# A change to a kernel

A Trainium2 kernel in Tile. Each change is traced through the code before it is run; then its result is given, and at the end why.

## The inputs

From the reference program:

~~~python
D_MODEL = 1024
BATCH = 1
SEQ = 512
DEPTH = 2
CHUNK = 64
N_MIXERS = 2
N_CONV_LAYERS = (DEPTH + 1) // 2
N_SSD_LAYERS = DEPTH // 2
N_MOD = 6
EPS = 1e-6
SC_WIDTH = 3
M_EXPAND = 2
M_D_INNER = M_EXPAND * D_MODEL
M_HEAD_DIM = 64
M_N_HEADS = M_D_INNER // M_HEAD_DIM
M_N_GROUPS = 8
M_HEADS_PER_GROUP = M_N_HEADS // M_N_GROUPS
M_D_STATE = 128
M_CONV_WIDTH = 4
M_CONV_DIM = M_D_INNER + 2 * M_N_GROUPS * M_D_STATE
M_IN_DIM = M_D_INNER + M_CONV_DIM + M_N_HEADS
SSD_CHUNK = CHUNK
D_FF = -(-8 * D_MODEL // (3 * 256)) * 256
DEPTH_2 = 1
HEAD_DIM = 64
A_HEADS = 8
A_KV_HEADS = 2
A_WINDOW = 128
B_HEADS = 8
B_KV_GROUPS = 2
CMP_BLOCK = 32
CMP_STRIDE = 16
CMP_HIDDEN = 256
SLC_BLOCK = 64
SLC_TOPK = 16
NSA_WINDOW = 512
NUM_BUCKETS = 32
MAX_DISTANCE = 128
D_FF_2 = 2816
CONV_WIDTH = 3
Q_BLOCK = 128
NEG = -1e30
BIG = 1e30
A_Q_DIM = A_HEADS * HEAD_DIM
A_KV_DIM = A_KV_HEADS * HEAD_DIM
B_Q_DIM = B_HEADS * HEAD_DIM
B_KV_DIM = B_KV_GROUPS * HEAD_DIM
def setup_inputs(seed=0):
    out = dict(first_inputs(seed))
    for name, value in second_inputs(seed + 1).items():
        if name != "x":
            out[name + "_2"] = value
    return out
def setup_inputs(seed=0):
    import zlib
    import numpy as np
    out = dict(_drawn_inputs(seed))
    spreads = {}
    factors = {'m_conv_b': 7.031,
     'm_d': 3.149,
     'm_norm_g': 8.0,
     'norm_mix_2': 8.0,
     'attn_sinks_2': 64.0,
     'cmp_pos_k_2': 8.0,
     'cmp_pos_v_2': 11.042,
     'norm_ffn_2': 4.268,
     'conv_b_2': 8.0}
    for name, (base, spread) in spreads.items():
        noise = np.random.default_rng([zlib.crc32(name.encode()), seed]).standard_normal(out[name].shape)
        drawn = base * np.exp(spread * noise) if base else spread * noise
        out[name] = __import__('jax').numpy.asarray(drawn.astype(out[name].dtype))
    for name, factor in factors.items():
        out[name] = (out[name] * factor).astype(out[name].dtype)
    return out
~~~

## The kernel

This version passes the check below. Parts that the changes do not touch are left out, as marked.

~~~python
import math
from contextlib import ExitStack
import numpy as np
import concourse.bass as bass
import concourse.tile as tile
from concourse import mybir
from concourse._compat import with_exitstack
from concourse.masks import make_identity
import concourse._compat as _compat
def _warn_once_fixed(msg, *args, **kwargs):
    pass
_compat.warn_once_per_call_stack = _warn_once_fixed
_compat.log.warn_once_per_call_stack = _warn_once_fixed
try:
    import concourse.bass as _b
    _b.log.warn_once_per_call_stack = _warn_once_fixed
except Exception:
    pass
F32 = mybir.dt.float32
F32R = mybir.dt.float32r
BF16 = mybir.dt.bfloat16
AF = mybir.ActivationFunctionType
OP = mybir.AluOpType
PSUM = bass.MemoryType.PSUM
EPS = 1e-6
D = 1024
T = 512
FF = 2816
KD = 8
KF = 22
def dram(ap, off, pat):
    return bass.AP(tensor=ap.tensor, offset=ap.offset + off, ap=pat)
class WeightStream:
    def __init__(self, nc, pool, raw_bufs, split_bufs):
        self.nc, self.pool = nc, pool
        self.rb, self.sb = raw_bufs, split_bufs
        self.items, self.subs = [], []
        self.loaded = self.split = self.used = 0
    def add(self, loads, shape, subs):
        self.items.append({"loads": loads, "shape": shape, "raw": None})
        for s in subs:
            self.subs.append((len(self.items) - 1, s))
    def add_in(self, w, cols, kd=KD, group=128):
        n = sum(c for _, c in cols)
        row = w.shape[-1]
        loads, o = [], 0
        for c0, c in cols:
            loads.append(((slice(None), slice(o, o + c)), dram(w, c0, [[row, 128], [128 * row, kd], [1, c]])))
            o += c
        subs = [(slice(None), slice(j, min(j + group, n))) for j in range(0, n, group)]
        self.add(loads, [kd, n], subs)
    def add_out(self, w, half, k0, nk):
        row = w.shape[-1]
        src = dram(w, k0 * 128 * row + half * 512, [[row, 128], [128 * row, nk], [1, 512]])
        subs = [(slice(j, min(j + 2, nk)), slice(None)) for j in range(0, nk, 2)]
        self.add([((slice(None), slice(None)), src)], [nk, 512], subs)
    def _load(self, upto):
        while self.loaded < min(upto + 1, len(self.items)):
            it = self.items[self.loaded]
            a, b = it["shape"]
            raw = self.pool.tile([128, 2048], F32, name="wraw", bufs=self.rb)
            it["raw"] = raw[:, :a * b].rearrange("p (a b) -> p a b", b=b)
            for (sa, sb), src in it["loads"]:
                self.nc.sync.dma_start(it["raw"][:, sa, sb], src)
            self.loaded += 1
    def _split(self, upto):
        while self.split < min(upto + 1, len(self.subs)):
# ... lines 68 to 71 left out
            h = self.pool.tile([128, 1024], F32R, name="wh", bufs=self.sb)
            l = self.pool.tile([128, 1024], F32R, name="wl", bufs=self.sb)
            h = h[:, :a * b].rearrange("p (a b) -> p a b", b=b)
            l = l[:, :a * b].rearrange("p (a b) -> p a b", b=b)
            self.nc.scalar.activation(h, raw, AF.Copy)
            self.nc.vector.tensor_tensor(l, raw, h.bitcast(F32), OP.subtract)
            self.subs[self.split] = (i, (h, l))
# ... lines 79 to 82 left out
    def prefetch(self, n):
        self._split(self.used + n - 1)
    def get(self, ahead=None):
        k = self.used
        self.used += 1
        self._split(k + (self.sb - 1 if ahead is None else ahead))
        return self.subs[k][1]
@with_exitstack
def kernel_body(ctx: ExitStack, tc: tile.TileContext, I, out, stop=None):
    nc = tc.nc
    pe, act, dve, pool, sync = nc.tensor, nc.scalar, nc.vector, nc.gpsimd, nc.sync
    const = ctx.enter_context(tc.tile_pool(name="const", bufs=1))
    wpool = ctx.enter_context(tc.tile_pool(name="wpool", bufs=3))
    keep = ctx.enter_context(tc.tile_pool(name="keep", bufs=1))
    phase = {}
    dpool = ctx.enter_context(tc.tile_pool(name="dpool", bufs=1, space=bass.MemoryType.DRAM))
    ctx.enter_context(tc.manual_schedule())
    ws = WeightStream(nc, wpool, 2, 4)
    def ps(name="ps"):
        return phase["psum"][1].tile([128, 512], F32, name=name, bufs=phase["banks"][name])
    def open_pool(key, name, **kw):
        st = ExitStack()
        phase[key] = (st, st.enter_context(tc.tile_pool(name=name, bufs=1, **kw)))
    def open_psum(name, **banks):
        if "psum" in phase:
            close_pool("psum")
        phase["banks"] = banks
        open_pool("psum", name, space=PSUM)
    def close_pool(key):
        phase.pop(key)[0].close()
    def work(shape, name, bufs=1, dt=F32):
        return phase["work"][1].tile(shape, dt, name=name, bufs=bufs)
    def hidden():
        return phase["hid"][1].tile([128, T], F32, name="hid", bufs=phase["nhid"])
    def tmp(name="t512", bufs=None, n=512, dt=F32):
        return work([128, n], name, bufs or phase.get("ntmp", 4), dt)
    def col(name="c1", bufs=8, n=1):
        return keep.tile([128, n], F32, name=name, bufs=bufs)
    open_psum("psum0", ps=5, py=2, pf=1)
    ident = const.tile([128, 128], F32, name="ident")
    make_identity(nc, ident)
    ones = const.tile([128, 128], F32, name="ones")
    nc.gpsimd.memset(ones, 1.0)
    def plan():
        def outw(w, nk):
            for half in range(2):
                for k in range(0, nk, 4):
                    ws.add_out(w, half, k, min(4, nk - k))
        for j in range(4):
            for g in (1, 2, 0):
# ... lines 133 to 149 left out
        def cmp_w1(w, i):
            ws.add([((slice(None), slice(None)), dram(w, i * 512 * 256, [[256, 128], [128 * 256, 4], [1, 256]]))],
                   [4, 256], [(slice(None), slice(None))])
# ... lines 153 to 155 left out
        for c0, n in ((1536, 128), (1664, 128), (2048, 24), (768, 128)):
            cmp_w1(*next(stages))
            ws.add_in(w2, [(c0, n)])
            cmp_w1(*next(stages))
        for c0, n in ((896, 128), (1792, 256), (1024, 256)):
            ws.add_in(w2, [(c0, n)])
# ... lines 162 to 176 left out
    def columns(src, rows, name, where=const):
        dst = where.tile([128, rows], F32, name=name)
        parts = []
        for r0 in range(0, rows, 128):
            n = min(128, rows - r0)
            t = work([128, 128], "tcol", 9)
            pool.dma_start(t[:n], dram(src, r0 * 128, [[128, n], [1, 128]]))
            parts.append((r0, n, t))
        def rest():
            for r0, n, t in parts:
                p = ps()
                pe.transpose(p[:, :n], t[:n], ident[:n, :n])
                dve.tensor_copy(dst[:, r0:r0 + n], p[:, :n])
        return dst, rest
    open_pool("work", "w0")
    c_col = const.tile([128, 8], F32, name="c_col")
    t8 = work([8, 128], "t8")
    sync.dma_start(t8, dram(I["c"], 0, [[128, 8], [1, 128]]))
    p0 = ps()
    pe.transpose(p0[:, :8], t8, ident[:8, :8])
    act.activation(c_col, p0[:, :8], AF.Silu)
    mod = dpool.tile([24, 512], F32, name="mod")
    ada_ps = {}
    def ada_load(n, s, bufs, queue):
        t = work([128, 2048], "big", bufs)
        queue.dma_start(t.rearrange("p (k c) -> p k c", k=2),
                        dram(I["ada_w"], 2 * s * 128 * 12288 + n * D, [[12288, 128], [128 * 12288, 2], [1, D]]))
        return t
    ada_in = {}
    def ada_begin(n):
        i, s, k = n // 6, (n // 3) % 2, n % 3
        b = work([2, D], "ab")
        pool.memset(b, 1.0 if k == 1 else 0.0)
        sync.dma_start(b[:1], dram(I["ada_b"], n * D, [[D, 1], [1, D]]))
        g = None
        if k:
            g = work([128, 512], "yg", 4)[:64]
            pool.memset(g, 1.0)
            for q in range(2):
                sync.dma_start(g[32 * q:32 * q + 1, :], dram(I["norm_g"], (4 * i + 2 * s + k - 1) * D + q * 512, [[512, 1], [1, 512]]))
        ada_in[n] = b, g
    def ada_step(n, s, raw, tag="py"):
        if s == 0:
            ada_ps[n] = ps(tag)
            for q in range(2):
                pe.matmul(ada_ps[n][32 * q:32 * q + 32, :], ones[:2, :32], ada_in[n][0][:, 512 * q:512 * q + 512],
                          start=True, stop=False, tile_position=(0, 32 * q))
        for k in range(2):
            for q in range(2):
                z = 32 * (2 * k + q)
                pe.matmul(ada_ps[n][z:z + 32, :], c_col[:, 2 * s + k:2 * s + k + 1].to_broadcast([128, 32]),
                          raw[:, D * k + 512 * q:D * k + 512 * q + 512], start=(s == 0 and k == 1), stop=(s == 3),
                          tile_position=(0, z))
    def ada_end(n):
        g, p = ada_in.pop(n)[1], ada_ps.pop(n)
        o = work([128, 512], "yg", 4)[:64]
        act.activation(o, p[64:], AF.Copy)
        dve.tensor_tensor(o, o, p[:64], OP.add)
        if g is not None:
            dve.tensor_tensor(o, o, g, OP.mult)
        for q in range(2):
            sync.dma_start(mod[2 * n + q:2 * n + q + 1, :], o[32 * q:32 * q + 1, :])
        return o
    class Ada:
        def __init__(self, rows, bufs):
            self.todo = [(n, s) for n in rows for s in range(4)]
            self.bufs, self.ready = bufs, []
            ada_begin(rows[0])
            for _ in range(bufs):
                self.load()
        def load(self):
            n = len(self.ready)
            if n < len(self.todo):
                self.ready.append(ada_load(*self.todo[n], self.bufs, pool))
        def step(self):
            if self.todo:
                n, s = self.todo.pop(0)
                ada_step(n, s, self.ready.pop(0))
                self.load()
                if s == 3:
                    ada_end(n)
                    if self.todo:
                        ada_begin(n + 1)
    def row(name, n):
        t = work([128, D], name)
        pool.dma_start(t, dram(mod[0:1, 0:1], n * D, [[0, 128], [1, D]]))
        return t
    def bcast(name, src, off, n=D):
        t = work([128, n], name)
        pool.dma_start(t, dram(src, off, [[0, 128], [1, n]]))
        return t
    x = []
    saved = dpool.tile([T, D], F32, name="saved")
    def open_x(name, src):
        open_pool("x", name, side="right")
        x[:] = [phase["x"][1].tile([128, D + 1], F32, name=f"x{b}") for b in range(4)]
        for b in range(4):
            pool.memset(x[b][:, D:], 32.0 * math.sqrt(EPS))
            sync.dma_start(x[b][:, :D], dram(src, b * 128 * D, [[D, 128], [1, D]]))
    open_pool("early", "early", side="right")
    early = phase["early"][1]
    mhalf = const.tile([128, 8], F32, name="mhalf")
    pool.memset(mhalf, -0.5)
    def rsqrt(v, n=1):
        y = col(f"r{n}", 4, n)
        pool.tensor_tensor(y, v, mhalf[:, :n], OP.pow)
        return y
    def mean_square(src, n, name="ms"):
        m = col(name, 6)
        junk = work([128, D + 1], "junk", 1, BF16)
        act.activation(junk[:, :n], src, AF.Square, scale=1.0 / 32.0, accum_out=m)
        return m
    class Split:
        def __init__(self):
            self.h = [keep.tile([128, 4, T], F32R, name=f"xh{i}") for i in range(2)]
            self.l = [keep.tile([128, 4, T], F32R, name=f"xl{i}") for i in range(2)]
            self.first = []
        def H(self, kt):
            return self.h[kt // 4][:, kt % 4, :]
        def L(self, kt):
            return self.l[kt // 4][:, kt % 4, :]
    hx = {}
    def hrow(b):
        if "hrow" not in phase or b % 2 == 0:
            phase["hrow"] = work([128, 2, D], "big", phase["nbig"])
        return phase["hrow"][:, b % 2, :]
    def scale_rows(b, A):
        h = hx[b] = hrow(b)
        if len(A) == 1:
            dve.tensor_tensor(h, x[b][:, :D], A[0], OP.mult)
        else:
            for i in range(2):
                sl = slice(512 * i, 512 * i + 512)
                dve.tensor_tensor(h[:, sl], x[b][:, sl], A[i], OP.mult)
    def diagonal(r):
        d = work([128, 128], "diag", 2)
        dve.tensor_scalar(d, ident, r, None, op0=OP.mult)
        return d
    def turn(b, diag, B, X, tag):
        h = hx.pop(b)
        r = []
        for i in range(2):
            p = ps(tag)
            for k in range(4):
                kt = 4 * i + k
                o = p[:, k * 128:(k + 1) * 128]
                if B is not None:
                    lhsT, rhs = B(kt)
                    pe.matmul(o, lhsT, rhs, start=True, stop=False)
                pe.matmul(o, h[:, kt * 128:(kt + 1) * 128], diag, start=(B is None), stop=True)
            p3 = p.rearrange("p (k t) -> p k t", k=4)
            act.activation(X.h[i][:, :, b * 128:(b + 1) * 128], p3, AF.Copy)
            r.append(p3)
        return r
    def low(b, r, X):
        sl = slice(b * 128, (b + 1) * 128)
        for i in range(2):
            dve.tensor_tensor(X.l[i][:, :, sl], r[i], X.h[i][:, :, sl].bitcast(F32), OP.subtract)
    def shift_rows(n):
        t = work([8, 128], "shift")
        pool.dma_start(t, dram(mod[0:1, 0:1], n * D, [[128, 8], [1, 128]]))
        return lambda kt: (t, ident[:8, kt:kt + 1].to_broadcast([8, 128]))
    def gemm_in(X, w, p, n=128, nk=KD, o=0):
        wh, wl = w
        for kt in range(nk):
            a, b = wh[:, kt, o:o + n], wl[:, kt, o:o + n]
            pe.matmul(p[:n], a, X.H(kt), start=(kt == 0), stop=False)
            pe.matmul(p[:n], a, X.L(kt), start=False, stop=False)
            pe.matmul(p[:n], b, X.H(kt), start=False, stop=(kt == nk - 1))
        return p
    def gemm_half(X, w, p, n, half):
        wh, wl = w
        s = slice(256 * half, 256 * half + 256)
        for kt in range(KD):
            a, b = wh[:, kt, :n], wl[:, kt, :n]
            pe.matmul(p[:n, s], a, X.H(kt)[:, s], start=(kt == 0), stop=False)
            pe.matmul(p[:n, s], a, X.L(kt)[:, s], start=False, stop=False)
            pe.matmul(p[:n, s], b, X.H(kt)[:, s], start=False, stop=(kt == KD - 1))
    class First:
        def __init__(self, X, ns):
            self.X, self.ns, self.w, self.p = X, ns, [], []
        def begin(self, upto):
            while len(self.w) < min(upto, len(self.ns)):
                i = len(self.w)
                self.w.append(ws.get(len(self.ns) - 1 - i))
                self.p.append(ps())
                gemm_half(self.X, self.w[i], self.p[i], self.ns[i], 0)
        def end(self):
            for i, n in enumerate(self.ns):
                gemm_half(self.X, self.w[i], self.p[i], n, 1)
                if i < len(self.ns) - 1:
                    ws.prefetch(i + 1)
            self.X.first = list(zip(self.p, self.ns))
    def gx(X, n=128, tag="ps"):
        if X.first:
            p, m = X.first.pop(0)
            assert m == n
            return p
        return gemm_in(X, ws.get(), ps(tag), n=n)
    TAIL = 4
    class OutHalf:
        def __init__(self, hid, nk, half, bufs=5):
            self.hid, self.nk, self.half, self.bufs = hid, nk, half, bufs
            self.banks = None
            self.tail = TAIL if half else 2
            self.parts, self.W, self.k = {}, {}, 0
        def split(self, k):
            if k < self.nk and k not in self.parts:
                h = work([128, T], "hh", self.bufs, F32R)
                l = work([128, T], "hl", self.bufs, F32R)
                act.activation(h, self.hid[k], AF.Copy)
                dve.tensor_tensor(l, self.hid[k], h.bitcast(F32), OP.subtract)
                self.parts[k] = (h, l)
        def mm(self, k, b):
            if self.banks is None:
                self.banks = [ps(t) for t in (("py", "py", "pf", "ps") if self.half else ("ps",) * 4)]
            h, l = self.parts[k]
            wh, wl = self.W[k]
            s = slice(b * 128, (b + 1) * 128)
            pe.matmul(self.banks[b], h[:, s], wh, start=(k == 0), stop=False)
            pe.matmul(self.banks[b], h[:, s], wl, start=False, stop=False)
            pe.matmul(self.banks[b], l[:, s], wh, start=False, stop=(k == self.nk - 1))
        def weights(self, k):
            if k % 2 == 0:
                w = ws.get(2 if self.half and k > self.nk - self.tail else None)
                for j in range(2):
                    self.W[k + j] = (w[0][:, j, :], w[1][:, j, :])
        def early(self, upto, last=6):
            k = self.k
            while k < upto:
                self.split(k)
                if k + 1 < last:
                    self.split(k + 1)
                self.weights(k)
                for b in range(4):
                    self.mm(k, b)
                k += 1
            self.k = k
# ... lines 415 to 428 left out
    def sublayer_out(hid, nk, G, A, B, first=None, gain=None, save=False, begun=None):
        yg, ss, t, r1, ms, dg, tp = {}, {}, {}, {}, {}, {}, {}
        X = Split() if first else None
        F = First(X, first) if first else None
        def half_done(b, bank):
            if gain is not None:
                xb = x[b][:, :512]
                dve.scalar_tensor_tensor(xb, bank, gain, xb, op0=OP.mult, op1=OP.add)
                return
            m = mean_square(bank, 512)
            ss[b] = col("ss", 4)
            pool.tensor_scalar(ss[b], m, EPS, None, op0=OP.add)
            yg[b] = work([128, 512], "yg", 4)
            dve.tensor_tensor(yg[b], bank, G[:, :512], OP.mult)
        def stats(b, bank):
            if gain is not None:
                t[b] = bank
                return
            m = mean_square(bank, 512)
            t[b] = tmp()
            dve.tensor_tensor(t[b], bank, G[:, 512:], OP.mult)
            v = col("v1", 4)
            pool.tensor_tensor(v, m, ss[b], OP.add)
            r1[b] = rsqrt(v)
        def update(b):
            lo, hi = x[b][:, :512], x[b][:, 512:D]
            if gain is None:
                dve.scalar_tensor_tensor(lo, yg[b], r1[b], lo, op0=OP.mult, op1=OP.add)
            dve.scalar_tensor_tensor(hi, t[b], gain if gain is not None else r1[b], hi, op0=OP.mult, op1=OP.add)
            if save:
                pool.dma_start(saved[b * 128:(b + 1) * 128, :], x[b][:, :D])
            ms[b] = mean_square(x[b], D + 1)
        def normed(b):
            ms[b] = rsqrt(ms[b])
            if first:
                scale_rows(b, [A])
# ... lines 465 to 492 left out
    def finish_first(X, F, B, dg, tp, last_diag):
        if 1 not in tp:
            tp[1] = turn(1, dg[1], B, X, "ps")
            low(1, tp[1], X)
        F.begin(2)
        tp[2] = turn(2, dg[2], B, X, "py")
        low(2, tp[2], X)
        last_diag()
        F.begin(4)
        tp[3] = turn(3, dg[3], B, X, "py")
        low(3, tp[3], X)
        F.end()
    def conv(src, taps, bias):
        y = tmp()
        n = len(taps)
        act.activation(y, src, AF.Identity, bias=bias, scale=taps[-1])
        for d in range(1, n):
            dve.scalar_tensor_tensor(y[:, d:], src[:, :T - d], taps[n - 1 - d], y[:, d:], op0=OP.mult, op1=OP.add)
        return y
# ... lines 512 to 547 left out
    def ssd(X):
        wp = phase["work"][1]
        G, R, P = 8, 4, 64
# ... lines 551 to 567 left out
        S = [128, 4, 32]
        v, u, s, s2, q, dt = (work([128, 128], n) for n in ("dv", "du", "dte", "ds", "dq", "dt"))
        cs, dte, dec, csT = u, s, s2, dtT
        csd = dpool.tile([32, T], F32, name="csd")
        def b3(r):
            return r[:, None, :].to_broadcast(S)
        def r3(t):
            return t.rearrange("p (c h) -> p c h", c=4)
# ... lines 576 to 594 left out
        def sum_step():
            pc = ps()
            pe.matmul(pc[:, :128], upper, v, start=True, stop=True)
            pe.matmul(pc[:, 128:256], ones, v, start=True, stop=True)
            dve.tensor_copy(cs, pc[:, :128])
            dve.tensor_tensor(dte, pc[:, 128:256], cs, OP.subtract)
            act.activation(dte, dte, AF.Exp)
            act.activation(dec, pc[:, 128:256], AF.Exp)
            dve.tensor_tensor(dte, dte, dt, OP.mult)
        def row_step():
            pt = ps()
            for c in range(4):
                pe.matmul(pt[:32, 128 * c:128 * c + 128], v[:, 32 * c:32 * c + 32], upper, start=True, stop=True)
            act.activation(csT[:32], pt[:32], AF.Copy)
            pool.dma_start(csd, csT[:32])
            load_cs(0)
# ... lines 611 to 613 left out
        def gemm(n):
            banks[n] = gx(X, tag={4: "py", 5: "pf"}.get(n % 6, "ps"))
        def pre(g, i):
            f = (2 * g, 2 * g + 1, 16 + g, 24 + g)[i]
            st.setdefault(g, {})[f"y{i}"] = conv(banks.pop(6 * g + i), [mconv[:, 32 * k + f:32 * k + f + 1] for k in range(4)],
                                                 mconvb[:, f:f + 1])
        def fin(g, i):
            d = st[g]
            name = ("x0", "x1", "B", "C")[i]
            d[name] = work([128, T], "f" + name, 2 if i < 2 else 1)
            act.activation(d[name], d.pop(f"y{i}"), AF.Silu)
        def post(g, i):
            if i < 4:
                pre(g, i)
                fin(g, i)
            else:
                z = st[g][f"z{i - 4}"] = work([128, T], "z", 2)
                act.activation(z, banks.pop(6 * g + i), AF.Silu)
        def cut(c):
            return slice(128 * c, 128 * c + 128)
        def decays(g):
            d = st[g]
            csb = d["csb"]
            seg = d["seg"] = work([128, R, T], "seg")
            for h in range(R):
                for c in range(4):
                    k = 32 * c + 4 * g + h
                    dve.tensor_scalar(seg[:, h, cut(c)], csb[:, h, cut(c)], cs[:, k:k + 1], 0.0,
                                      op0=OP.subtract, op1=OP.min)
        def seg_exp(g):
            seg = st[g]["seg"]
            act.activation(seg, seg, AF.Exp)
        def ce_exp(g):
            d = st[g]
            csb = d["csb"]
            ce = d["ce"] = work([128, R, 384], "ce")
            act.activation(ce, csb[:, :, 128:], AF.Exp)
            load_cs(g + 1)
        def load_cs(g):
            if g < G:
                csb = st.setdefault(g, {})["csb"] = work([128, R, T], "csb")
                pool.dma_start(csb, dram(csd[0:1, 0:1], 4 * g * T, [[0, 128], [T, R], [1, T]]))
        def part1(g):
            d = st[g]
            p = ps()
            for c in range(4):
                pe.matmul(p[:, cut(c)], d["B"][:, cut(c)], d["C"][:, cut(c)], start=True, stop=True)
            mm = work([128, T], "mm", 2)
            dve.tensor_tensor(mm.rearrange("p (c t) -> p c t", c=4), p.rearrange("p (c t) -> p c t", c=4),
                              upper[:, None, :].to_broadcast([128, 4, 128]), OP.mult)
            dve.tensor_tensor(d["seg"], d["seg"], mm[:, None, :].to_broadcast([128, R, T]), OP.mult)
            dve.tensor_tensor(d["ce"], d["ce"],
                              d["C"][:, None, 128:].to_broadcast([128, R, 384]), OP.mult)
        def turn_b(g):
            d = st[g]
            p = ps()
            for c in range(3):
                pe.transpose(p[:, cut(c)], d["B"][:, cut(c)], ident)
            bt = d["bt"] = work([128, 384], "bt")
            act.activation(bt, p[:, :384], AF.Copy)
        def part2(g):
            d = st[g]
# ... lines 676 to 686 left out
        def part3(g):
# ... lines 688 to 691 left out
            for c in range(3):
                if c != 1:
                    p = ps()
                pp.append(p[:, 256 * (c % 2):256 * (c % 2) + 256])
                pe.matmul(pp[c], d["bt"][:, cut(c)], d["xde"][:, c, :], start=True, stop=True)
            for c in range(3):
                S1 = work([128, 256], "state", 3)
# ... lines 699 to 706 left out
        def part4(g, j):
            d = st[g]
            p = ps("py")
            for e in range(2):
                h = 2 * j + e
                for c in range(4):
                    o = p[64 * e:64 * e + 64, cut(c)]
                    pe.matmul(o, d["xdt"][:, c, 64 * h:64 * h + 64], d["seg"][:, h, cut(c)], start=True, stop=(c == 0),
                              tile_position=(0, 64 * e))
                    if c:
                        pe.matmul(o, d["S"][c][:, 64 * h:64 * h + 64], d["ce"][:, h, cut(c - 1)], start=False, stop=True,
                                  tile_position=(0, 64 * e))
            y = tmp()
# ... lines 720 to 725 left out
        def part5(g):
            d = st[g]
            p = ps("pf" if g == G - 1 else "ps")
            for c in range(4):
                for j in range(2):
                    pe.matmul(p[:, c:c + 1], d[f"sq{j}"][:, cut(c)], ones[:, :1], start=(j == 0), stop=(j == 1))
            v = col("v4", 2, 4)
            dve.tensor_scalar(v, p[:, :4], EPS, None, op0=OP.add)
            d["r"] = rsqrt(v, 4)
        def part6(g):
            d = st.pop(g)
            p = ps("pf" if g == G - 1 else "ps")
            for c in range(4):
                pe.matmul(p[:, cut(c)], d["r"][:, c:c + 1].to_broadcast([128, 128]), ident, start=True, stop=True)
            for j in range(2):
                h = hidden()
                f = 2 * g + j
                dve.scalar_tensor_tensor(h, d[f"z{j}"], mnorm[:, f:f + 1], p, op0=OP.mult, op1=OP.mult)
                hid.append(h)
        todo = {}
        def at(n, *fs):
            todo.setdefault(n, []).extend(fs)
        def do(f, *a):
            return lambda: f(*a)
# ... lines 750 to 777 left out
        out = OutHalf(hid, 2 * G, 0, 2)
        at(6 * G - 3, do(out.split, 0), do(out.split, 1))
        for n in range(6 * G):
            gemm(n)
            for f in todo.pop(n, []):
                f()
        out.early(1)
        part4(G - 1, 0)
        out.early(2)
        part4(G - 1, 1)
        out.early(3)
        part5(G - 1)
        out.early(4)
        part6(G - 1)
        out.early(6)
        return hid, out
    def bias_tables():
        oh = work([33, 2048], "onehot")
        pool.dma_start(oh, I["t5_onehot"])
        tab = work([33, 16], "tab")
        last = work([32, 8], "last")
        pool.memset(tab, -1e30)
        pool.dma_start(tab[:32], I["rel_bias_table_2"])
        pool.dma_start(last, dram(I["rel_bias_table_2"], 31 * 16 + 8, [[0, 32], [1, 8]]))
        dve.tensor_tensor(tab[:32, 8:], tab[:32, 8:], last, OP.subtract)
        for k in range(2):
            p = ps("pf")
            pe.matmul(p[:8, :384], tab[:, 8 * k:8 * k + 8], oh[:, 1024 + 512 * k:1024 + 512 * k + 384], start=True, stop=True)
            r = work([8, 384], "brow8", 2)
            act.activation(r, p[:8, :384], AF.Copy)
            pool.dma_start(bias_row[8 * k:8 * k + 8, :], r)
        pool.dma_start(bias_rep, dram(bias_row[0:1, 0:1], 0, [[0, 128], [384, 16], [1, 384]]))
        for s0 in range(0, 55, 28):
            p = ps("pf")
            n = min(28, 55 - s0)
            for s in range(s0, s0 + n):
                o = 512 - 16 * (s - 24) - 31
                pe.matmul(p[:, 8 * (s - s0):8 * (s - s0) + 8], oh[:, o:o + 128], tab[:, 8:], start=True, stop=True)
            act.activation(cmp_bias[:, :, s0:s0 + n].rearrange("p h s -> p s h"),
                           p[:, :8 * n].rearrange("p (s h) -> p s h", h=8), AF.Copy)
    def attention(X):
        att = phase["att"][1]
        yB = att.tile([128, 4, T], F32, name="yB")
        def near_bias(k):
            t = work([128, 8, 256], "bias")
            pool.dma_start(t, dram(bias_rep[0:1, 0:1, 0:1], 127 + 8 * k * 384, [[16 * 384 - 1, 128], [384, 8], [1, 256]]))
            return t
        bias = {"a": near_bias(0)}
        sink = work([128, 8], "sink")
        pool.dma_start(sink, dram(I["attn_sinks_2"], 0, [[0, 128], [1, 8]]))
        nsink = work([128, 8], "nsink")
        pool.tensor_scalar(nsink, sink, -1.0, None, op0=OP.mult)
        zero = work([128, 1], "zero")
        pool.memset(zero, 0.0)
        late = work([128, 1], "late")
        pool.memset(late, 1.0)
        pool.affine_select(late, late, pattern=[[0, 1]], compare_op=OP.is_ge, fill=0.0, base=-31, channel_multiplier=1)
        w2k = work([128, 2, 128], "w2k")
        w2v = work([128, 2, 64], "w2v")
        for e in range(2):
            pool.dma_start(w2k[:, :, 64 * e:64 * e + 64], dram(I["cmp_w2_k_2"], 0, [[64, 128], [64 * 128, 2], [1, 64]]))
        pool.dma_start(w2v, dram(I["cmp_w2_v_2"], 0, [[64, 128], [64 * 128, 2], [1, 64]]))
        val = {}
        def halves(e):
            return slice(64 * e, 64 * e + 64), slice(64 - 64 * e, 128 - 64 * e)
        def q_stack(p, g):
            r = []
            a, b = halves(g)
            for e in range(2):
                t = work([128, T], "qs", 8, F32R)
                o = halves(e)[0]
                act.activation(t[a], p[o], AF.Copy, scale=0.125)
                dve.scalar_tensor_tensor(t[b], p[o], 0.125, t[a].bitcast(F32), op0=OP.mult, op1=OP.subtract)
                r.append(t)
            return r
        def k_stack(p, n):
            l = work([128, T], f"kl{n}", 1, F32R)
            r = []
            for g in range(2):
                h = work([128, T], f"kh{n}", 2, F32R)
                a, b = halves(g)
                act.activation(h[a], p[a], AF.Copy)
                act.activation(h[b], p[a], AF.Copy)
                dve.tensor_tensor(l[a], p[a], h[a].bitcast(F32), OP.subtract)
                r.append((h, l))
            return r
        def qk(out, q, k, g, keys):
            a = halves(g)[0]
            pe.matmul(out, q, k[0][:, keys], start=True, stop=False)
            pe.matmul(out, q[a], k[1][a, keys], start=False, stop=True)
        def v_copy(p):
            t = tmp()
            act.activation(t, p, AF.Copy)
            return t
        def v_stack(t, n):
            q = ps()
            for c in range(4):
                pe.transpose(q[:, 128 * c:128 * c + 128], t[:, 128 * c:128 * c + 128], ident)
            v = work([128, 2, 4, 128], f"v{n}", 1, F32R)
            q4 = q.rearrange("p (c g e) -> p g c e", c=4, g=2)
            for g in range(2):
                act.activation(v[:, g, :, :64], q4[:, g], AF.Copy)
                dve.tensor_tensor(v[:, g, :, 64:], q4[:, g], v[:, g, :, :64].bitcast(F32), OP.subtract)
            return v
        def gemm_steps(out, n=128, X=X, nk=KD, w=None, o=0):
            wh, wl = w or ws.get(2)
            p = ps("pf")
            for kt in range(nk):
                a, b = wh[:, kt, o:o + n], wl[:, kt, o:o + n]
                pe.matmul(p[:n], a, X.H(kt), start=(kt == 0), stop=False)
                pe.matmul(p[:n], a, X.L(kt), start=False, stop=False)
                pe.matmul(p[:n], b, X.H(kt), start=False, stop=(kt == nk - 1))
                yield
            out.append(p)
        class Compress:
            def __init__(self, z, pos, key):
                self.z, self.pos, self.key = z, pos, key
                t = att.tile([128, T], F32, name="ga", bufs=8)
                u = att.tile([128, T], F32, name="ga", bufs=8)
                self.blk, self.u = t[:, :256], t[:, 256:]
                self.h, self.l = u[:, :256].bitcast(F32R), u[:, 256:].bitcast(F32R)
                self.prepare(0)
            def prepare(self, s):
                blk = self.blk.rearrange("p (m g c) -> p m g c", m=4, g=2)
                pool.memset(blk[:, :, :, 31:], 0.0)
                for g in range(2):
                    a = self.z[g][:, 8 * s:8 * s + 8]
                    a = bass.AP(tensor=a.tensor, offset=a.offset, ap=[list(a.ap[0]), [2, 4], [16, 31]])
                    dve.tensor_tensor(blk[:, :, g, :31], a, self.pos[:, 4 * s:4 * s + 4, None].to_broadcast([128, 4, 31]),
                                      OP.add)
                act.activation(self.h, self.blk, AF.Copy)
                dve.tensor_tensor(self.l, self.blk, self.h.bitcast(F32), OP.subtract)
            def stage(self, s):
# ... lines 911 to 924 left out
            def gelu(self, p):
                h, u = self.blk[:64], self.u[:64]
                act.activation(h, p, AF.Copy)
                act.activation(u, p, AF.Square)
                dve.tensor_scalar(u, u, 0.044715, 1.0, op0=OP.mult, op1=OP.add)
                dve.tensor_tensor(u, u, h, OP.mult)
                act.activation(u, u, AF.Tanh, scale=math.sqrt(2 / math.pi))
                dve.scalar_tensor_tensor(h, u, 1.0, h, op0=OP.add, op1=OP.mult)
            def hidden(self):
                p = ps()
                for j in range(2):
                    pe.transpose(p[:, 64 * j:64 * j + 64], self.blk[:64, 128 * j:128 * j + 128], ident[:64, :64])
                self.hT = self.u[:, :128]
                act.activation(self.hT, p[:, :128], AF.Copy, scale=0.5)
                later(2, self.out)
            def out(self):
                p, hT = ps(), self.hT
                if self.key == "kc":
# ... lines 943 to 946 left out
                    for g in range(2):
                        h = work([128, 32], f"kch{g}", 1, F32R)
                        c = slice(32 * g, 32 * g + 32)
                        act.activation(h, p[:, c], AF.Copy)
                        dve.tensor_tensor(l[:, c], p[:, c], h.bitcast(F32), OP.subtract)
                        r.append((h, l[:, c]))
# ... lines 953 to 959 left out
                pv = p[:32, :128].rearrange("p (g e) -> p g e", g=2)
                act.activation(vc[:, :, :64], pv, AF.Copy)
                dve.tensor_tensor(vc[:, :, 64:], pv, vc[:, :, :64].bitcast(F32), OP.subtract)
                val["vc"] = vc
        ga, gb, yA = [], [], []
        class Parts:
            def __init__(self, pairs):
                self.pairs = pairs
            def H(self, kt):
                return self.pairs[kt // 2][0][:, kt % 2, :]
            def L(self, kt):
                return self.pairs[kt // 2][1][:, kt % 2, :]
        def fillers():
            b = []
            def wait(key, n):
                while done[key] < n:
                    yield "unit"
            cmp = []
            for key, pos in (("kc", pos_k), ("vc", pos_v)):
                yield from gemm_steps(b)
                p = b.pop()
                z = []
                for g in range(2):
                    t = att.tile([128, T], F32, name="ga", bufs=8)
# ... lines 984 to 988 left out
            def k_sel():
                yield from gemm_steps(b)
                val["ks"] = k_stack(b.pop(), 1)
            def v_sel():
                yield from gemm_steps(b)
                t = v_copy(b.pop())
                later(3, lambda: val.__setitem__("vs", v_stack(t, 1)))
# ... lines 996 to 999 left out
                def turned():
                    p = ps()
                    for c in range(4):
                        pe.transpose(p[:, 24 * c:24 * c + 24], t[:24, 128 * c:128 * c + 128], ident[:24, :24])
                    gates = work([128, 4, 3, 8], "gates")
                    dve.tensor_scalar(gates, p[:, :96].rearrange("p (c h b) -> p c b h", c=4, h=8), 1.0, 0.5,
                                      op0=OP.add, op1=OP.mult)
                    val["gates"] = gates
                later(3, turned)
            def queries(g):
                r = []
                for _ in range(2):
                    yield from gemm_steps(b)
                    r += q_stack(b.pop(), g)
                val[f"qB{g}"] = r
            def products():
                yield from k_sel()
                yield from v_sel()
                yield from gate()
                yield from wait("S", 4)
                yield from queries(0)
            rest = products()
# ... lines 1022 to 1028 left out
            yield from rest
            yield from wait("S", 8)
            yield from gemm_steps(b)
            val["kw"] = k_stack(b.pop(), 0)
            yield from gemm_steps(b)
            yield from wait("V", 14)
            t = v_copy(b.pop())
            later(3, lambda: val.__setitem__("vw", v_stack(t, 0)))
            yield from queries(1)
            yield from wait("Y", 8)
            YA = Parts(yA)
            for h in range(2):
                a = []
                for _ in range(4):
                    yield from gemm_steps(b)
                    t = att.tile([128, T], F32, name="ga", bufs=8)
# ... lines 1045 to 1052 left out
            for i in range(8):
                yield from gemm_steps(b)
                if i % 2 == 0:
                    t = att.tile([128, 2, T], F32R, name="ya", bufs=4).bitcast(F32)
# ... lines 1057 to 1061 left out
        def later(n, f):
            soon.append([n, f])
        def tick():
            r = next(fill, "end")
            if r != "unit":
                for e in list(soon):
                    e[0] -= 1
                    if e[0] < 0:
                        soon.remove(e)
                        e[1]()
            return r
        def pump(n):
            while n > 0 and tick() not in ("unit", "end"):
                n -= 1
        def drain(key):
            while key not in val:
                assert tick() != "unit"
        class Unit:
            def __init__(self, kind, g, qb):
                self.kind, self.g, self.qb = kind, g, qb
                self.nk = {"a": 256 if qb else 128, "c": 32}.get(kind, 128 * (qb + 1))
                self.nb = max(1, self.nk // 128)
                self.per = min(4, 512 // self.nk)
                self.hs = slice(4 * g, 4 * g + 4)
                self.P = [None] * 4
                self.t = {}
                self.banks = 4 // self.per
                self.z = None
            def scores(self, i):
# ... lines 1091 to 1104 left out
                if kind == "c":
# ... lines 1106 to 1109 left out
                    P = work([128, 4, 32], "Pc", 2)
# ... lines 1111 to 1129 left out
                for r in range(self.per * i, self.per * i + self.per):
                    P = self.P[r] = Pi[:, (r % self.per) * nk:(r % self.per) * nk + nk]
# ... lines 1132 to 1135 left out
                    dve.tensor_tensor_reduce(P[:, far:nk], o[:, far:], bt[:, 4 * g + r, 256 - near:], scale=-1.0,
                                             scalar=self.mf[:, r:r + 1] if far else 3e38, op0=OP.add, op1=OP.min,
                                             accum_out=n[:, r:r + 1])
            def exps(self, i):
# ... lines 1140 to 1147 left out
                if kind == "a":
                    s = nsink[:, self.hs][:, mine]
                    dve.tensor_tensor(n[:, mine], n[:, mine], s, OP.min)
                for r in range(self.per * i, self.per * i + self.per):
                    act.activation(self.P[r], self.P[r], AF.Exp, bias=n[:, r:r + 1], scale=-1.0,
# ... lines 1153 to 1174 left out
            def turn(self, c):
                n = min(128, self.nk)
                p = ps()
                for r in range(4):
                    P = self.P[:, r, :] if self.kind == "c" else self.P[r]
                    pe.matmul(p[:n, 128 * r:128 * r + 128], P[:, n * c:n * c + n], self.d[:, r, :], start=True, stop=True)
                h = work([128, T], "pth", 2, F32R)
                l = work([128, T], "ptl", 2, F32R)
                act.activation(h[:n], p[:n], AF.Copy)
                dve.tensor_tensor(l[:n], p[:n], h[:n].bitcast(F32), OP.subtract)
                self.t[c] = h[:n], l[:n]
# ... lines 1186 to 1190 left out
                    Y[0] = ps("py")
# ... lines 1192 to 1198 left out
            def collect(self, Yb):
                g, qb = self.g, self.qb
                t = tmp()
                act.activation(t[:64], Yb[64:], AF.Copy)
                cols = slice(128 * qb, 128 * qb + 128)
                y = work([128, 2, 128], "s") if self.kind == "a" else yB[:, 2 * g:2 * g + 2, cols]
# ... lines 1205 to 1207 left out
                if self.kind == "a":
                    if qb == 0:
                        yA.append([att.tile([128, 2, T], F32R, name="ya", bufs=4) for _ in range(2)])
                    h, l = yA[g]
                    act.activation(h[:, :, cols], y, AF.Copy)
                    dve.tensor_tensor(l[:, :, cols], y, h[:, :, cols].bitcast(F32), OP.subtract)
                    done["Y"] += 1
        Y = [None]
        val["qA"] = []
        for _ in range(4):
            val["qA"] += q_stack(gx(X), len(val["qA"]) // 4)
        val["kA"] = k_stack(gx(X), 0)
        t = v_copy(gx(X))
        open_psum("psum1", ps=4, py=2, pf=2)
        units = [Unit("a", g, qb) for g in range(2) for qb in range(4)]
        units += [Unit(k, g, qb) for g in range(2) for qb in range(4) for k in "csw"]
# ... lines 1224 to 1228 left out
        slot = None
        for d in sorted(due, reverse=True):
            for u in reversed(due[d]):
                for i in reversed(range(u.banks)):
# ... lines 1233 to 1260 left out
        while tick() != "end":
            pass
        open_psum("psum2", ps=5, py=2, pf=1)
        return yB, ga, gb
    PER_SLOT = 2
    def pace(i):
        return 6 if i < 14 else 4
    class Split4:
        def __init__(self, y, name):
            self.h = work([128, 4, T], name + "h", 1, F32R)
            self.l = work([128, 4, T], name + "l", 1, F32R)
            act.activation(self.h, y, AF.Copy)
            dve.tensor_tensor(self.l, y, self.h.bitcast(F32), OP.subtract)
        def H(self, kt):
            return self.h[:, kt, :]
        def L(self, kt):
            return self.l[:, kt, :]
    def merge(yB, ga, gb):
        YB = Split4(yB, "yb")
        hid = []
        for k in range(8):
            if k % 2 == 0:
                w = ws.get()
            p = gemm_in(YB, w, ps(), nk=4, o=128 * (k % 2))
            h = hidden()
            dve.scalar_tensor_tensor(h, gb[k], 1.0, p, op0=OP.add, op1=OP.mult)
            dve.tensor_tensor(h, h, ga[k], OP.add)
            hid.append(h)
        return hid
    phase["nbig"] = 8
    params = [
        columns(I["a_conv_w"], 24, "aconv", early),
        columns(I["m_conv_w"], 128, "mconv", early),
        columns(I["m_conv_b"], 32, "mconvb", early),
        columns(I["m_norm_g"], 16, "mnorm", early),
        columns(I["conv_w_2"], 132, "cw2"),
        columns(I["conv_b_2"], 44, "cb2"),
        columns(I["cmp_pos_k_2"], 16, "pos_k"),
        columns(I["cmp_pos_v_2"], 16, "pos_v"),
    ]
    aconv, mconv, mconvb, mnorm, cw2, cb2, pos_k, pos_v = (p[0] for p in params)
    raws = {}
    for n in (1, 0):
        ada_begin(n)
        raws[n] = [ada_load(n, s, 8, sync) for s in range(4)]
        if n:
            open_x("x0", I["x"])
    ws._load(ws.rb - 1)
    for p in params:
        p[1]()
    rows = {}
    for n in (1, 0):
        for s in range(4):
            ada_step(n, s, raws[n][s], "pf")
        rows[n] = ada_end(n)
        if n:
            A = []
            for q in range(2):
                p = ps()
                pe.matmul(p, ones[32 * q:32 * q + 1, :], rows[1][32 * q:32 * q + 1, :], start=True, stop=True)
                A.append(p)
            r0 = [rsqrt(mean_square(x[b], D + 1)) for b in range(4)]
            dg = {b: diagonal(r0[b]) for b in range(2)}
    def B(kt):
        q = kt // 4
        return rows[0][32 * q:32 * q + 1, 128 * (kt % 4):128 * (kt % 4) + 128], ones[32 * q:32 * q + 1, :]
    X = Split()
    F = First(X, [128] * 4)
    tp = {}
    scale_rows(0, A)
    scale_rows(1, A)
    for b in range(4):
        if b < 2:
            tp[b] = turn(b, dg[b], B, X, "py")
            low(b, tp[b], X)
            scale_rows(b + 2, A)
            dg[b + 2] = diagonal(r0[b + 2])
    finish_first(X, F, B, dg, tp, lambda: None)
    bias_row = dpool.tile([16, 384], F32, name="bias_row")
    bias_rep = dpool.tile([128, 16, 384], F32, name="bias_rep")
    cmp_bias = const.tile([128, 8, 55], F32, name="cmp_bias")
    bias_tables()
    close_pool("work")
    phase.update(nhid=8, nbig=2)
    open_pool("hid", "h0")
    open_pool("work", "w1")
    hid = []
    ada = Ada((2, 3, 4), 2)
    def fill_a(k):
        ada.step()
    for j in range(0, 8, 2):
        k = 3 * (j // 2)
        cs = []
        for _ in range(2):
            p = gx(X)
            t = tmp()
            act.activation(t, p, AF.Copy)
            cs.append(t)
        fill_a(k)
        ys = []
        for i in range(2):
            p = gx(X)
            u = tmp()
            dve.tensor_tensor(u, cs[i], p, OP.mult)
            f = j + i
            ys.append(conv(u, [aconv[:, 8 * k + f:8 * k + f + 1] for k in range(3)], 0.0))
# ... lines 1367 to 1373 left out
    X = sublayer_out(hid, 8, row("rowG", 2), row("rowA", 4), shift_rows(3), [128] * 4)
# ... lines 1375 to 1381 left out
    X = sublayer_out(hid, KF, row("rowG", 5), row("rowA", 7), shift_rows(6), [32, 128, 128, 128])
# ... lines 1383 to 1393 left out
    X = sublayer_out(hid, 16, row("rowG", 8), row("rowA", 10), shift_rows(9), [128] * 4, begun=begun)
# ... lines 1395 to 1400 left out
    X = sublayer_out(hid, KF, row("rowG", 11), bcast("rowA", I["norm_mix_2"], 0), None, [128] * 4, save=True)
# ... lines 1402 to 1419 left out
    X = sublayer_out(hid, 8, None, bcast("rowA", I["norm_ffn_2"], 0), None, [128] * 4, gain=0.5)
# ... lines 1421 to 1431 left out
_INS = ['x', 'c', 'ada_w', 'ada_b', 'norm_g', 'a_w_in', 'a_conv_w', 'a_w_out', 'm_w_in', 'm_conv_w', 'm_conv_b',
# ... lines 1433 to 1436 left out
_OUTS = [((1, 512, 1024), 'float32')]
def _onehot():
    import numpy as _np
    def bucket(d):
        if d < 16:
            return d
        return min(31, 16 + int(math.log(d / 16) / math.log(8) * 16))
    m = _np.zeros((33, 2048), _np.float32)
    for i in range(1024):
# ... lines 1446 to 1452 left out
_CONSTS = {"t5_onehot": _onehot()}
def kernel(**inputs):
# ... lines 1455 to 1461 left out
    for name in _INS + list(_CONSTS):
        a = _np.ascontiguousarray(_CONSTS[name] if name in _CONSTS else inputs[name])
        arrays[f"in_{name}_dram"] = a
        args[name] = nc.dram_tensor(f"in_{name}_dram", a.shape, _mybir.dt.from_np(a.dtype), kind="ExternalInput").ap()
    outs = [nc.dram_tensor(f"out_{i}_dram", s, _mybir.dt.from_np(_np.dtype(d)), kind="ExternalOutput").ap()
# ... lines 1467 to 1472 left out
~~~

## The check

Each version is built for the chip and then run in the instruction-level simulator with its race detector on. The run must end, and the outputs must be finite and agree with the reference within bounds. A version can fail by a data race, a semaphore race, a deadlock, NaN or inf, wrong values, a read of memory that it has not written, or a refusal by the build. The simulator fills memory that was never written with NaN and refuses most reads of bytes that still belong to an earlier tile. Tile gives a tile its slot at its first write; tiles of one tag take their slots in the order in which the code first writes them, while other ready work may be reordered; a deadlock over slots is found when the kernel is built.

## Change 1, to the kernel above

~~~diff
--- before.py
+++ after.py
@@ -206,12 +206,12 @@
     def ada_begin(n):
         i, s, k = n // 6, (n // 3) % 2, n % 3
         b = work([2, D], "ab")
-        pool.memset(b, 1.0 if k == 1 else 0.0)
+        dve.memset(b, 1.0 if k == 1 else 0.0)
         sync.dma_start(b[:1], dram(I["ada_b"], n * D, [[D, 1], [1, D]]))
         g = None
         if k:
             g = work([128, 512], "yg", 4)[:64]
-            pool.memset(g, 1.0)
+            dve.memset(g, 1.0)
             for q in range(2):
                 sync.dma_start(g[32 * q:32 * q + 1, :], dram(I["norm_g"], (4 * i + 2 * s + k - 1) * D + q * 512, [[512, 1], [1, 512]]))
         ada_in[n] = b, g
@@ -799,22 +799,27 @@
         pool.memset(tab, -1e30)
         pool.dma_start(tab[:32], I["rel_bias_table_2"])
         pool.dma_start(last, dram(I["rel_bias_table_2"], 31 * 16 + 8, [[0, 32], [1, 8]]))
+        yield
         dve.tensor_tensor(tab[:32, 8:], tab[:32, 8:], last, OP.subtract)
+        for s0 in range(0, 55, 28):
+            p = ps()
+            n = min(28, 55 - s0)
+            for s in range(s0, s0 + n):
+                o = 512 - 16 * (s - 24) - 31
+                pe.matmul(p[:, 8 * (s - s0):8 * (s - s0) + 8], oh[:, o:o + 128], tab[:, 8:], start=True, stop=True)
+                if s == s0 + 13:
+                    yield
+            act.activation(cmp_bias[:, :, s0:s0 + n].rearrange("p h s -> p s h"),
+                           p[:, :8 * n].rearrange("p (s h) -> p s h", h=8), AF.Copy)
+            yield
         for k in range(2):
-            p = ps("pf")
+            p = ps()
             pe.matmul(p[:8, :384], tab[:, 8 * k:8 * k + 8], oh[:, 1024 + 512 * k:1024 + 512 * k + 384], start=True, stop=True)
             r = work([8, 384], "brow8", 2)
             act.activation(r, p[:8, :384], AF.Copy)
             pool.dma_start(bias_row[8 * k:8 * k + 8, :], r)
+        yield
         pool.dma_start(bias_rep, dram(bias_row[0:1, 0:1], 0, [[0, 128], [384, 16], [1, 384]]))
-        for s0 in range(0, 55, 28):
-            p = ps("pf")
-            n = min(28, 55 - s0)
-            for s in range(s0, s0 + n):
-                o = 512 - 16 * (s - 24) - 31
-                pe.matmul(p[:, 8 * (s - s0):8 * (s - s0) + 8], oh[:, o:o + 128], tab[:, 8:], start=True, stop=True)
-            act.activation(cmp_bias[:, :, s0:s0 + n].rearrange("p h s -> p s h"),
-                           p[:, :8 * n].rearrange("p (s h) -> p s h", h=8), AF.Copy)
     def attention(X):
         att = phase["att"][1]
         yB = att.tile([128, 4, T], F32, name="yB")
@@ -1299,6 +1304,11 @@
         columns(I["cmp_pos_v_2"], 16, "pos_v"),
     ]
     aconv, mconv, mconvb, mnorm, cw2, cb2, pos_k, pos_v = (p[0] for p in params)
+    bias_row = dpool.tile([16, 384], F32, name="bias_row")
+    bias_rep = dpool.tile([128, 16, 384], F32, name="bias_rep")
+    cmp_bias = const.tile([128, 8, 55], F32, name="cmp_bias")
+    tables = bias_tables()
+    next(tables)
     raws = {}
     for n in (1, 0):
         ada_begin(n)
@@ -1312,6 +1322,11 @@
     for n in (1, 0):
         for s in range(4):
             ada_step(n, s, raws[n][s], "pf")
+            if n == 0:
+                next(tables)
+        if n == 0:
+            scale_rows(0, A)
+            scale_rows(1, A)
         rows[n] = ada_end(n)
         if n:
             A = []
@@ -1327,8 +1342,6 @@
     X = Split()
     F = First(X, [128] * 4)
     tp = {}
-    scale_rows(0, A)
-    scale_rows(1, A)
     for b in range(4):
         if b < 2:
             tp[b] = turn(b, dg[b], B, X, "py")
@@ -1336,10 +1349,8 @@
             scale_rows(b + 2, A)
             dg[b + 2] = diagonal(r0[b + 2])
     finish_first(X, F, B, dg, tp, lambda: None)
-    bias_row = dpool.tile([16, 384], F32, name="bias_row")
-    bias_rep = dpool.tile([128, 16, 384], F32, name="bias_rep")
-    cmp_bias = const.tile([128, 8, 55], F32, name="cmp_bias")
-    bias_tables()
+    for _ in tables:
+        pass
     close_pool("work")
     phase.update(nhid=8, nbig=2)
     open_pool("hid", "h0")
~~~

### Trace

1. The hunks in order.
- `ada_begin`: the memsets of `b` (tag "ab", [2,1024]) and `g` (tag "yg", partitions 0..63) move from Pool to DVE.
- `bias_tables` becomes a generator. The `cmp_bias` loop comes before the `bias_row` loop, and PSUM tag "pf" becomes "ps" for all four banks.
- `bias_row`, `bias_rep` and `cmp_bias` are created earlier, followed by `tables = bias_tables(); next(tables)`.
- Startup loop: `next(tables)` runs after each `ada_step` of n = 0. `scale_rows(0, A)` and `scale_rows(1, A)` run before `ada_end(0)` instead of after `First`.
- After `finish_first`, the generator is exhausted with `for _ in tables`.

2. DVE memsets. Can DVE write these operands? Both are F32 in SBUF from partition 0, and the Trainium skill's vector pages list memset as a VectorE operation. Does the bias DMA into `b[:1]` still follow it? Both accesses are to the same tile, so the tracked write-after-write orders them, with the semaphore now coming from DVE. For n = 0, k = 0, rows 0 and 1 are zero and then row 0 is loaded; `ones[:2, :32]` reads both rows. For n = 1, k = 1, row 1 is 1.0, giving the added one. `g` is full over 64 partitions before rows 0 and 32 are replaced. No read is unwritten.

3. Could the DVE memset block its in-order queue in later `Ada.step` calls? `ada_begin(n + 1)` needs the "ab" slot, last read by the s = 0 matmuls of the previous n, which were written earlier. It needs a "yg" slot in the same count and order as before. The schedule is manual, so the wait points at earlier instructions; PE, in turn, does not depend on DVE work written after the memset. No cycle appears.

4. Generator count. The yields are: one after the DMAs, two for s0 = 0, two for s0 = 28, and one after the `brow8` loop, six in all.
- The first `next` reaches yield 1.
- n = 0, s = 0: the subtract, then matmuls s = 0..13; yield 2.
- s = 1: matmuls 14..27, the copy to `cmp_bias[:, :, 0:28]`; yield 3.
- s = 2: n = 27, matmuls 28..41; yield 4. The test `s == s0 + 13` is 41, inside 28..54.
- s = 3: matmuls 42..54, the copy of columns 28..54; yield 5.
- The final loop does both `brow8` rounds, yield 6, then the `bias_rep` DMA and the end.
No `StopIteration` arises, and all 55 columns are written.

5. Names and first reads. `bias_row`, `bias_rep` and `cmp_bias` are bound before the first `next`. `tab` gets -1e30 over 33 rows, then rows 0..31 from DRAM, and `last` is loaded before the subtract. `oh` is loaded whole by `pool.dma_start(oh, I["t5_onehot"])`. The reordered loops both read `tab` after the subtract, as they did before. `bias_row` rows 0..7 and 8..15 are written before the DMA that reads it, and DRAM tiles are tracked. All the work tiles live in `w0`, and `close_pool("work")` comes after exhaustion.

6. PSUM during the startup. "pf" has one bank. `ada_ps[1]` takes it and its last reads are in `ada_end(1)`. `ada_ps[0]` then holds it from s = 0 to `ada_end(0)`. Had the tables kept "pf" they would have blocked here; they use "ps". Of the five "ps" banks, `A` holds two. The first table bank is a third, freed by its ACT copy at s = 1; the second table bank brings the live count to three again. It fits.

7. Does interleaving break the accumulation of `ada_ps[0]`? The table matmuls use `start=True` in another bank, and the zero region described in the Trainium skill's PSUM page covers only the bank containing the output. `pf` bits are therefore untouched. Inside the table bank each matmul is a single-shot group on 8 disjoint columns; clearing other columns' bits does not clear their data, and nothing accumulates. A pause at s = 13 changes nothing. The ACT copy waits for all matmuls of its own bank, so there is no same-bank overlap.

8. Row tiles: could table and ada matmuls collide? The table contraction is 33 partitions from 0, the ada one is 128 (or 2), and they write different banks. The two-bank `A` matmuls, from partitions 0 and 32, are unchanged.

9. The two `brow8` banks after `finish_first`. `First` holds four "ps" banks in `X.first`, not read until `gx(X)` in the next phase. `A` was last read by `scale_rows(3, A)`, written before `F.begin(2)`, so four plus one is five. Round k = 0 takes the fifth bank and its ACT copy ends its use. Round k = 1 needs a bank: is it the freed fifth or, under strict rotation, one of First's? Strict rotation would put it on First's bank 0, whose reader comes later on ACT, a deadlock. Tile's scheduler allocates slots from a free pool, with a release after all of a tile's accessors, so the fifth bank is reused. This closes on the free pool; it is the thinnest margin in the change.

10. "big" slots. The eight `ada_load` tiles fill all eight buffers. `hrow(0)` now allocates the ninth after `ada_step(0, 3)`, when n = 1's raws were read by PE long before. `hrow(1)` is the other half of the same tile. `hrow(2)` allocates a tenth during the b = 0 trip, as before. `ada_step` does not depend on `scale_rows`, so there is no cycle.

11. Are the operands of the moved `scale_rows` ready? `A` is built in the n = 1 pass, x is loaded by `open_x` when n = 1, and `h` is a fresh tile. Each `tensor_tensor` has one PSUM input, `A[i]`, and one SBUF input, which satisfies the one-PSUM-input rule. `ada_end(0)` follows on DVE and reads the `pf` bank only after its last matmul. `turn` pops `hx[0]` and `hx[1]`, set under the same keys. `x` is not modified in between, so the values are the same.

12. `brow8` has 2 buffers and two uses. Space: every tag, shape and buffer count of `w0`, `const` and `dpool` is as before; only creation order changes. The left-out lines of `_split` and `plan` are not altered, and the weight order is the same because `bias_tables` takes nothing from `ws`.

13. Weighing. No step leads to a race, an unwritten read or a changed value. The riskiest new access is the k = 1 `p = ps()` in the `brow8` loop with four First banks live; `act.activation(r, p[:8, :384], AF.Copy)` of round k = 0 frees the fifth bank, given free-pool slots. A rotation of slots would make it a build-time deadlock, the main remaining doubt. The forecast is a pass.

Verdict before the run: it passes the check (chance of passing: 86 in 100).

### Result

The version deadlocked.

~~~text
DeadlockException: Deadlock detected!
Tile ab_160 (needed by I-161, InstMemset from kernel.py::209) is waiting for a slot of tag 'ab' (without tag= or offset=, a tile's tag is its name) of pool 'w0' (bufs=1); all of that tag's slots are held by ab_130.
Tile ps_190 (needed by I-191, InstMatmult from kernel.py::188) is waiting for a slot of tag 'ps' (without tag= or offset=, a tile's tag is its name) of pool 'psum0' (bufs=5); all of that tag's slots are held by ps_175, ps_178, ps_181, ps_184, ps_187.
If the tiles on a line above must be live at the same time, raise bufs= for their tag or give some of them another tag.
  line 1479, in kernel: with _tile.TileContext(nc) as tc:
~~~

## Trying a fix

The message names two waits. I-161 is the memset of `b` at line 209: `ab_160`, for n = 0, needs the one "ab" slot, held by `ab_130` of n = 1. That slot is freed by `ada_step(1, 0)`, whose matmuls follow the `p[1]()` transposes on PE. I-191, a transpose at line 188, needs a "ps" bank for `ps_190`; `ps_175` to `ps_187` hold all five. `dve.tensor_copy` frees those, but it stands on DVE behind I-161. The change to `dve.memset(b, ...)` closed this ring; on Pool the memset held up no copy. A repair must put the parameter copies ahead of the n = 0 memset. Moving the `p[1]()` loop before the `ada_begin` loop does so, with the memset kept on DVE and no second "ab" buffer taking 4 KiB per partition.

~~~diff
--- before.py
+++ after.py
@@ -1310,4 +1310,6 @@
     tables = bias_tables()
     next(tables)
+    for p in params:
+        p[1]()
     raws = {}
     for n in (1, 0):
@@ -1317,6 +1319,4 @@
             open_x("x0", I["x"])
     ws._load(ws.rb - 1)
-    for p in params:
-        p[1]()
     rows = {}
     for n in (1, 0):
~~~

The transposes need only `ident` and Pool loads already issued, so DVE copies free every bank before I-161. That memset then waits for `ada_step(1, 0)`, whose inputs come from earlier sync and DVE work. No tag, shape or buffer count changes. The generator still has six yields for five `next` calls and the closing loop. A hidden fault could remain in the `brow8` banks beside the four banks of `First`, or in a left-out line. Chance of passing: 88 in 100.

The patched version passed the check.

The pass confirms that no deadlock remains, `brow8` banks included; it was not run on a chip. The patch cures the fault and keeps the change whole. It gives up an overlap: the `ada_w` loads on sync now wait, through the first memset and bias DMA, for the parameter copies. "A repair must put the parameter copies ahead" is false: `pool.memset(b, ...)` for n = 0 would also break the ring. The inputs of `ada_step(1, 0)` do not all come "from earlier sync and DVE work" either: `ones` is written by Pool and `c_col` by ACT. Both are written earlier and wait for nothing behind I-161, so the order still holds. No other printed place needs mending.

## Why change 1 failed

Under `tc.manual_schedule()` an instruction that waits for a slot holds up everything behind it on its engine. The slot's release must therefore not depend on anything in that queue behind the wait. Before change 1 the waiting memset stood on Pool, and nothing behind it there was needed for the "ps" copies or for the matmuls that release "ab". DVE could go on emptying the banks.

On a chip. The build stops while the instructions are being ordered, so no program exists and nothing reaches a chip.

The trace in hindsight. Step 3 went wrong. It asked about blocking only "in later `Ada.step` calls" and closed with "PE, in turn, does not depend on DVE work written after the memset". In the startup loop `ada_begin(n)` runs for 1 and then 0 before any `ada_step`, so the release of "ab" is written after the waiting memset. Step 2 examined the moved memset for legality and data order but never for its slot.

Laying out the DVE and PE queues from `ada_begin(1)` to `ada_step(1, 0)`, with `ps=5` and the block counts of `params`, would have shown the cycle. Five blocks or fewer would have fitted in the five "ps" banks; `params` has nine, and the two of `cw2`, 132 wide, are the fifth and the sixth. Step 6 counted the banks only from `ada_ps[1]` and `A` on and left these blocks out.

Step 9 took the second `brow8` bank for the thinnest margin. The patched version keeps that code, and it builds there.

To carry over. When an instruction that first writes a tile moves to another in-order engine under a manual schedule, find where the tile's slot is released. Then check that nothing leading to that release needs work queued behind the moved instruction, counting PSUM banks along the way, at startup as well as in the steady loop.
